# A change to a kernel

A Trainium2 kernel in raw Bass. Each change is traced through the code before it is run; then its result is given, and at the end why.

## The inputs

From the reference program:

~~~python
D_MODEL = 1024
BATCH = 1
SEQ = 1024
DEPTH = 1
CHUNK = 64
HEAD_DIM = 64
EPS = 1e-6
ROPE_THETA = 10000.0
A_HEADS = 4
A_LEFT_CHUNKS = 8
A_BAND = (A_LEFT_CHUNKS + 1) * CHUNK
REL_CLIP = 128
B_HEADS = 4
IDX_HEADS = 4
IDX_DIM = 64
TOPK_MAX = 256
Q_BLOCK = 128
C_WIDTH = 512
C_BLOCKS = 8
C_BLOCK_DIM = C_WIDTH // C_BLOCKS
C_CONV = 4
LRU_C = 8.0
N_BRANCH = 3
A_WIDTH = A_HEADS * HEAD_DIM
B_WIDTH = B_HEADS * HEAD_DIM
MIX_WIDTH = A_WIDTH + B_WIDTH + C_WIDTH
D_FF = -(-8 * D_MODEL // (3 * 256)) * 256
IN_SPLITS = (A_WIDTH, A_WIDTH, A_WIDTH,
             B_WIDTH, B_WIDTH, B_WIDTH,
             IDX_HEADS * IDX_DIM, IDX_DIM, IDX_HEADS,
             C_WIDTH, C_WIDTH,
             N_BRANCH * D_MODEL)
D_IN = sum(IN_SPLITS)
DEPTH_2 = 2
GRID_W = 64
CTX_LEN = 256
NEG = -1e30
ROPE_DIM = 64
A_HEADS_2 = 8
A_KV_HEADS = 2
A_HEAD_DIM = ROPE_DIM
A_WINDOW = 128
B_HEAD_DIM = ROPE_DIM
C_HEADS = 4
C_Q_RANK = 256
C_KV_RANK = 128
C_NOPE_DIM = 128
C_ROPE_DIM = ROPE_DIM
def setup_inputs(seed=0):
    out = dict(first_inputs(seed))
    for name, value in second_inputs(seed + 1).items():
        if name != "x":
            out[name + "_2"] = value
    return out
def setup_inputs(seed=0):
    import zlib
    import numpy as np
    out = dict(_drawn_inputs(seed))
    spreads = {}
    factors = {'g_mix': 4.74,
     'qk_gain_a': 8.0,
     'rel_bias': 8.0,
     'qk_gain_b': 8.0,
     'g_idx_k': 8.0,
     'conv_b': 2.806,
     'lru_ba': 8.0,
     'lru_bx': 8.0,
     'b_gate': 8.0,
     'g_ffn': 3.933,
     'ev_norm_g_2': 8.0,
     'ev_b_ada_2': 3.501,
     'ev_a_sink_2': 8.0,
     'ev_b_lambda_2': 8.0,
     'ev_b_subln_g_2': 8.0,
     'od_norm_g_2': 8.0,
     'od_b_ada_2': 5.267,
     'od_c_q_norm_g_2': 8.0,
     'od_c_kv_norm_g_2': 8.0,
     'od_d_rpb_2': 64.0,
     'final_norm_g_2': 9.018}
    for name, (base, spread) in spreads.items():
        noise = np.random.default_rng([zlib.crc32(name.encode()), seed]).standard_normal(out[name].shape)
        drawn = base * np.exp(spread * noise) if base else spread * noise
        out[name] = jnp.asarray(drawn.astype(out[name].dtype))
    for name, factor in factors.items():
        out[name] = (out[name] * factor).astype(out[name].dtype)
    return out
~~~

## The kernel

This version passes the check below. Parts that the changes do not touch are left out, as marked.

~~~python
import functools
import numpy as np
import concourse.bass as bass
from concourse import mybir
F = mybir.dt.float32
R = mybir.dt.float32r
ACT = mybir.ActivationFunctionType
ALU = mybir.AluOpType
AX = mybir.AxisListType
P = 128
T = 1024
TC = 1280
# ... lines 13 to 20 left out
def weight_tiles():
    tiles = [("ikw", 8, 68), ("iq0", 8, 128), ("iq1", 8, 128)]
# ... lines 23 to 29 stand in the diff
        tiles += [(f"{x[0]}v{x[1]}", 8, 128)]
        if n < 3:
# ... lines 32 to 66 left out
    at, out = 0, {}
# ... lines 68 to 71 left out
VECS = [("g_mix", 8), ("aq_g", 1), ("ak_g", 1), ("bq_g", 1), ("bk_g", 1), ("ik_g", 1), ("conv_w", 16),
        ("conv_b", 4), ("lru_ba", 4), ("lru_bx", 4), ("lam", 4), ("b_gate", 24), ("g_ffn", 8),
# ... lines 74 to 80 stand in the diff
        out[name] = (at, n)
        at += n
# ... lines 83 to 89 left out
class Lane:
# ... lines 91 to 93 left out
    def says(self, signal, key):
        signal.count += signal.by
        if signal.by == 1:
            self.n += 1
            who, n = self.name, self.n
            self.newest = (signal, key)
        else:
            who, n = signal, signal.count
        signal.table[key] = (signal.count, who, n, dict(self.seen))
        return signal.sem, signal.by
    def wait_ge(self, signal, key):
        if key not in signal.known:
            assert not self.e.real, key
            return
        count, who, n, past = signal.known[key]
        if self.seen.get(who, 0) >= n:
            return
        if self.e.real:
            self.e.engine.wait_ge(signal.sem, count)
        for x, m in past.items():
            if self.seen.get(x, 0) < m:
                self.seen[x] = m
        self.seen[who] = n
    def fence(self, at, wait=True):
# ... lines 118 to 122 left out
class Chip:
    def __init__(self, engine=None):
        self.engine, self.real = engine or self, engine is not None
    def count(self, *a, **k):
        return self
    then_inc = matmul = transpose = activation = copy = mul = dma_start = tensor_tensor = tensor_scalar = count
# ... lines 129 to 132 left out
        self.nc, self.at, self.n, self.marks = nc, (nc.sbuf_base + 63) // 64 * 64, 0, []
# ... lines 134 to 146 left out
        self.at = self.marks.pop()
    def over(self, at):
        self.marks.append(self.at)
        self.at = at
        return _Over(self)
class _Over:
    def __init__(self, mem):
        self.mem = mem
    def __enter__(self):
        return self.mem
    def __exit__(self, *a):
        self.mem.at = self.mem.marks.pop()
class Step:
    def __init__(self, kind, **what):
        self.kind = kind
        self.what = {name: list(x) if isinstance(x, list) else x for name, x in what.items()}
    def __getitem__(self, name):
        return self.what.get(name)
# ... lines 165 to 171 stand in the diff
        made = {name: Signal(nc, name) for name in SIGNALS}
        self.all = list(made.values())
        (self.eps, self.lin, self.mean, self.swap, self.tok, self.qk, self.turn, self.pv, self.idx, self.lrum, self.mod, self.peak, self.cross, self.side, self.rows,
# ... lines 175 to 181 stand in the diff
        self.ring = [Signal(nc, f"ring{n}", 16) for n in range(RING)]
        self.out = Signal(nc, "out", 16)
        self.all += self.move + self.gate_store + self.raw + self.ring + [self.out]
    def again(self):
        for s in self.all:
            s.again()
class Plan:
    def __init__(self, nc, S):
        self.nc, self.S, self.steps, self.n = nc, S, [], 0
        self.PS = nc.alloc_psum_tensor("PS", [P, 4096], F)
        self.bank_free = [[] for _ in range(8)]
# ... lines 193 to 199 left out
    def add(self, kind, **what):
        self.steps.append(Step(kind, **what))
    def bank(self, b):
        return self.PS[:, 512 * b:512 * b + 512]
# ... lines 204 to 211 left out
    def move(self, out, in_, after=(), on="pool"):
        n = self.id()
        if on == "act":
            slot = self.gate_stores % GATE_STORES
            self.gate_stores += 1
            signal, before = self.S.gate_store[slot], self.gates_moved[slot]
            self.gates_moved[slot] = (signal, n)
        else:
            slot = self.moves % MOVES
            self.moves += 1
            signal, before = self.S.move[slot], self.moved[slot]
# ... lines 223 to 231 left out
        self.jobs, self.left, self.done = jobs, steps, 0
    def pull(self, n):
        for _ in range(n):
# ... lines 235 to 239 left out
        for _ in self.jobs:
# ... lines 241 to 253 left out
class Attention:
    def __init__(self, p, mem, s_banks, pt_banks, o_banks, fill_banks, E, second=(), two=False, plain=False):
        self.p, self.S = p, p.S
# ... lines 257 to 268 left out
    def use(self, E, free=()):
# ... lines 270 to 331 left out
    def queue(self, u):
# ... lines 333 to 359 left out
        def multiply(g, r, there):
            last = g == len(groups) - 1
            h, l = ([None if x is None else x[:, 256 * i:256 * i + 256] for i in range(2)] for x in (self.pth[r], self.ptl[r]))
            if two:
                rows = [slice(64 * i, 64 * i + 64) for i in range(2)]
# ... lines 365 to 375 left out
            if last:
                out, rows, gate, free = u["evac"]
# ... lines 378 to 389 left out
    def both(self, fronts):
# ... lines 391 to 404 left out
        halves.sort(key=lambda x: (x["t"], x["h"]))
        passes = whole + halves
        first, last, written = {}, {}, {}
# ... lines 408 to 502 left out
class Crossed:
    def __init__(self, p, mem, ring, o_banks, fill_banks, np=4):
        self.p, self.S, self.PS = p, p.S, p.PS
        self.ring, self.o_banks, self.fill_banks = ring, o_banks, fill_banks
        self.P = [mem([P, 2, 512]) for _ in range(np)]
        self.acc = [mem([P, 2, 512]) for _ in range(2)]
        self.scratch = mem([P, 3, 512])
        self.U, self.L, self.G = (self.scratch[:, i, :] for i in range(3))
# ... lines 511 to 513 left out
        self.nr = self.nx = 0
# ... lines 515 to 527 left out
        r, at, free = self.next_ring()
        n = self.p.id()
        parts, ops = [], []
# ... lines 531 to 540 left out
    def tops(self, mm, m, after, m_free, mw=None, mc=None, sinks=(), sink=None, p_=None, ph=None, pl=None):
        r, at, free = self.next_ring()
        n = self.p.id()
        S = self.S
        rows = mm.shape[1]
# ... lines 546 to 553 left out
        r, at, free = self.next_ring()
# ... lines 555 to 565 left out
        for c, w, L, X in masks:
# ... lines 567 to 600 left out
        self.before = [(self.S.lo, ("x", x["n"]))]
    def gather(self, x, q0, qn, values, first, last, after, one=None, extra=None):
# ... lines 603 to 615 left out
        free = [t for b in self.o_banks for t in self.p.bank_free[b]] if first else []
        self.p.add("gather", x=x["n"], lead=lead, sums=sums, there=there, free=free, after=list(after))
        self.last_pv = (self.S.pv, ("x", x["n"]))
    def settle(self, w, gate=None, gate_there=(), y=None, y_free=(), then=None):
# ... lines 620 to 622 left out
        U, L, G = self.U[:, 0:w], self.L[:, 0:w], self.G[:, 0:w]
        parts = [(L, o[1]), (U, o[0])]
# ... lines 625 to 672 left out
def schedule(nc, S, w, vec_d, cst_d, tab_d, xT, ctxT, biasA, biasD, lruw, out):
    W_AT, _ = weight_offsets()
    V_AT, NVEC = offsets(VECS)
    C_AT, NCST = offsets(CONSTS)
    p = Plan(nc, S)
    mem = Memory(nc)
    PS, bank, bank_free, take, move = p.PS, p.bank, p.bank_free, p.take, p.move
# ... lines 680 to 696 left out
    rc, lam_t, nsink, epst = small[:, 0:32], small[:, 32:40], small[:, 40:48], small[:, 48:49]
    mods = {kind: (mem([P, 24, 2]), mem([P, 8, 2])) for kind in ("ev", "od")}
    csil = mem([P, 16])
    def vc(name, i=0, n=1):
        a = V_AT[name][0] + i
        return vec[:, a:a + n]
    def cc(name, r=P, n=None):
        a, m = C_AT[name]
        return cst[0:r, a:a + (n or m)]
    ident = cc("ident")
    p.ident, p.nsink, p.lam_t, p.vc = ident, nsink, lam_t, vc
    order = [x for x in weight_tiles() if x[0][:2] not in ("ea", "oa")]
# ... lines 709 to 711 left out
    parts = {}
    def w_load(upto):
        while st["load"] < min(upto, len(order)):
# ... lines 715 to 718 left out
            p.add("wload", i=i, out=raw[s][:, 0:kt * m], in_=w[at:at + P * kt * m].rearrange("(p c) -> p c", p=P),
                  signal=S.raw[s], free=raw_free[s])
# ... lines 721 to 738 left out
        _, kt, m = order[i]
# ... lines 740 to 750 left out
    def linear_steps(name, rhs, chunks, evac, rows=P, banks=None, ahead=2, ks=None):
# ... lines 752 to 766 left out
        for _ in linear_steps(*args, **kw):
            pass
    def two_sets(jobs, first, then, side, **kw):
        for name, rhs, evac in jobs:
# ... lines 771 to 773 left out
        for _ in steps:
# ... lines 775 to 783 left out
        done = 0
# ... lines 785 to 801 left out
    def split(hi, lo, src, after=()):
# ... lines 803 to 810 left out
        def add(self, c, x, tn, after=()):
            self.flush()
            r = self.rs[c][:, 0:tn]
            n = p.id()
            if c not in self.t:
                p.add("square", n=n, x=x, q=r, r=None, after=list(after))
                self.t[c] = [(S.square, n)]
                return
            i = self.n % len(self.sq)
            self.n += 1
            p.add("square", n=n, x=x, q=self.sq[i][:, 0:tn], r=None, after=list(after) + self.free[i])
            self.behind = n, c, i, r, self.sq[i][:, 0:tn]
# ... lines 823 to 828 left out
    def norm_bufs(ns, nr, nt, pieces=None):
# ... lines 830 to 832 left out
    def roots(b, tiles, after, width=1, eps=True, at_=None):
# ... lines 834 to 838 left out
        p.add("cols", n=n, parts=[(o[:, width * y:width * y + width], terms) for y, terms in enumerate(tiles)],
              after=list(after), free=bank_free[b])
        p.add("root", n=n, rs=d, ps=o, eps=epst[:, 0:1] if eps else None, free=rc_free[s] if at_ is None else [])
        bank_free[b] = [(S.root, n)]
        return n, d, s, width, at_ is None
    def spread(b, of, y0, tn, m=P):
        n, d, s, width, shared = of
        parts = []
# ... lines 847 to 860 left out
        for _ in norm_steps(out_events, *args, **kw):
            pass
        return out_events
    def norm_steps(out_events, src, kt, ones, chunks, g, shift, ready, hi, lo, bufs, sums=None, only=None, own=None):
# ... lines 865 to 877 left out
        def rest_of():
            m, key, how = low.pop(0)
# ... lines 880 to 907 left out
        evac.events = events
# ... lines 909 to 912 left out
    def post(items, bufs, between=None, after=()):
# ... lines 914 to 916 left out
        for w0 in range(0, len(work), deep):
# ... lines 918 to 923 left out
            normed = [c for c in batch if c["gain"] is not None]
# ... lines 925 to 927 left out
                c["of"] = roots(take(), by_tiles(c["x"], c["tn"], heads(c["rows"])), [(S.square, n)], c["rows"] // 64)
# ... lines 929 to 936 left out
            for c in batch:
                if c["swap"]:
                    b = take()
                    o = bank(b)[0:c["rows"], 0:c["tn"]]
                    cos, sin = (tabs[0:c["rows"], i, c["t0"]:c["t0"] + c["tn"]] for i in range(2))
# ... lines 942 to 948 left out
            last = []
# ... lines 950 to 960 left out
        for _ in token_major_steps(z, tiles, parts_, z_events, None, out_t):
# ... lines 962 to 975 left out
    def post_steps(items, bufs, banks, done):
        free = [[] for _ in bufs]
        work = [(it, t0, tn) for it in items for t0, tn in it[1]]
        for w0 in range(0, len(work), len(bufs)):
# ... lines 980 to 983 left out
            normed = [c for c in batch if c["gain"] is not None]
# ... lines 985 to 990 left out
                c["of"] = roots(take(banks), by_tiles(c["x"], c["tn"], heads(P)), [c["sq"]], 2)
# ... lines 992 to 1000 left out
            for c in batch:
                if c["swap"]:
                    b = take(banks)
                    o = bank(b)[:, 0:c["tn"]]
                    cos, sin = (tabs[:, a, c["t0"]:c["t0"] + c["tn"]] for a in range(2))
# ... lines 1006 to 1014 left out
        for n, _ in enumerate(main):
# ... lines 1016 to 1019 left out
    def y_store(j, yt, n, after=()):
        return move(y_d[j][:, 0:n], yt[:, 0:n], after)
    with mem:
        mem([P, 7872])
        low_end = mem.at
        X = mem([P, 8, T])
        bufs = [norm_bufs(2, 1, 3) for _ in CH1]
        ld, blam = mem([P, 64]), mem([P, 256])
    t_c = [move(vec[:, :], vec_d[:, 0:NVEC]), move(cst[:, :], cst_d)]
    t_x = {(k, t0): move(X[:, k, t0:t0 + tn], xT[k][:, t0:t0 + tn]) for t0, tn in CH1 for k in range(8)}
    t_blam = move(blam[:, :], vec_d[:, NVEC:NVEC + 256])
    t_tab = move(tabs[:, :, :], tab_d[0].rearrange("a p t -> p a t"))
    p.add("begin", eps=epst[:, :], after=t_c)
    w_load(NRAW)
    with mem:
# ... lines 1035 to 1060 stand in the diff
            lambda k: [t_x[k, CH1[c][0]]], lambda k, t0, tn: Hh[:, k, t0:t0 + tn], lambda k, t0, tn: Hl[:, k, t0:t0 + tn],
            (bufs[c][0], {c: bufs[c][1][0]}, bufs[c][2], bufs[c][3]), sums, [c], take)
# ... lines 1063 to 1070 left out
    p.add("cond", csil=csil[:, :], cond=vc("cond", 0, 16))
    first = first_norm(0, first_sums(0))
# ... lines 1073 to 1075 left out
    m_fetch(RING, [t_x[7, 0]])
    finish(first)
    with mem:
        score = [mem([P, 128 * (b + 1)]) for b in range(8)]
        with mem:
            z = [mem([P, T]) for _ in range(3)]
            assert mem.at <= low_end
            iqh, iql = [mem([P, T], R) for _ in range(2)], [mem([P, T], R) for _ in range(2)]
            ikh, ikl = mem([P, T], R), mem([P, T], R)
            tmp = [mem([P, 512]) for _ in range(8)]
# ... lines 1086 to 1092 stand in the diff
                gens.append(linear_steps(name, h_rhs, CH1, e_, rows=r, ahead=3 - j))
                ev.append(e_.events)
            ik, q0, q1 = gens
            def steps_of(g, n):
                for _ in range(n):
# ... lines 1098 to 1106 stand in the diff
            steps_of(q1, 4)
            finish(second)
            normed = [t for k in range(8) for t in h_ready[k, 512]]
            steps_of(q1, 4)
            p.add("ready", on="dve", after=[t_tab])
            p.add("ready", on="pool", after=[t_tab] + normed)
            p.add("ready", on="act", after=normed)
            items = {"k": (z[2], 64, vc("ik_g"), ikh, ikl, ev[0]), "q0": (z[0], P, None, iqh[0], iql[0], ev[1]),
# ... lines 1115 to 1135 left out
            def begin(name, c):
# ... lines 1137 to 1140 left out
                cos, sin = (tabs[0:rows_, a, t0:t0 + tn] for a in range(2))
                n = t_of["rot", name, c] = p.id()
                p.add("rotate", n=n, o=bank(b)[0:rows_, 0:tn], swap=cc("swap32", rows_, rows_), z=zz[0:rows_, t0:t0 + tn],
                      cos=cos, sin=sin, x=x, y=y, after=t_of.get((name, c), events[c:c + 1]), free=bank_free[b],
# ... lines 1145 to 1170 left out
            steps_of(q1, 4)
            begin("k", 0)
            begin("k", 1)
# ... lines 1174 to 1191 stand in the diff
                  ident=ident[64:68, 64:68], wi=wi[:, :, :], after=ev[0], free=bank_free[b])
            bank_free[b] = [(S.score, "wi")]
            p.add("ready", on="pe", after=qk_t + [d1, d2])
            r_free = [[], []]
            nr = 0
            for b in range(2, 8):
                n = 128 * (b + 1)
                sc = score[b]
                for h in range(4):
# ... lines 1201 to 1205 left out
                    p.add("index", n=m, parts=[(PS[:, 512 * s0 + c0:512 * s0 + c0 + min(512, n - c0)],
# ... lines 1207 to 1209 left out
                          ps=PS[:, 512 * s0:512 * s0 + n], relu=relu[nr % 2][:, 0:n], wi=wi[:, b, h:h + 1], sc=sc[:, :],
                          free=free, free_relu=r_free[nr % 2], h=h, b=b, edge=sc[0:64, n - 64:n])
                    for x_ in banks:
# ... lines 1213 to 1222 stand in the diff
            c8, nc8, sa, sb_, sc_, sd_ = (mem([P, 4]) for _ in range(6))
            p.add("decay", lam=vc("lam", 0, 4), c8=c8[:, :], nc8=nc8[:, :], sa=sa[:, :], sb=sb_[:, :], sc=sc_[:, :],
# ... lines 1225 to 1232 left out
            gl = [mem([P, T]) for _ in range(4)]
            gate = [mem([P, T]) for _ in range(2)]
# ... lines 1235 to 1247 stand in the diff
                modulate()
            def lru_conv(c):
                p.add("conv", c=c, gl=gl[c][:, :], gl_done=gl_t[c], u=u[:, :], x=[xc[c][:, j:j + T] for j in range(4)],
                      w=[vc("conv_w", 4 * j + c) for j in range(4)], b=vc("conv_b", c), x_done=xc_t[c])
# ... lines 1252 to 1267 left out
            for n_g in range(24):
                d, i, x = n_g // 3, n_g % 3, n_g % 2
                gd, gf, g_t = gate[x], g_free[x], []
                def ev_s(o, t0, tn, done):
                    n = p.id()
                    p.add("sigmoid", n=n, d=gd[:, t0:t0 + tn], o=o, bias=vc("b_gate", 8 * i + d),
                          after=[done] + gf)
                    g_t.append((S.evac, n))
                    return [(S.evac, n)]
# ... lines 1277 to 1295 stand in the diff
            yt = zv
            qh, ql, kh, kl = (mem([P, T], R) for _ in range(4))
# ... lines 1298 to 1392 left out
    with mem:
# ... lines 1394 to 1404 left out
        for d in range(8):
            get, kt, release, event = w_get(f"wb{d}")
            for c, (t0, tn) in enumerate(CH1):
                for place, (i, k0, k1) in enumerate(((2, 4, 8), (0, 0, 2), (1, 2, 4))):
                    b = take()
                    key = (f"wb{d}", c, i)
# ... lines 1411 to 1425 left out
    with mem:
        X = mem([P, 8, TC])
# ... lines 1428 to 1454 left out
        def modulated(kind, bufs, sums, only):
            m_, g_ = mods[kind]
# ... lines 1457 to 1515 left out
        mod, gs = mods["ev"]
# ... lines 1517 to 1521 left out
    with mem:
        at = Crossed(p, mem, [(0, 1), (2, 3)], (4, 5), [6, 7])
# ... lines 1524 to 1540 left out
        def turned(z, events):
# ... lines 1542 to 1544 left out
            for t0, tn in CH1:
                n = p.id()
                cos, sin = (tabs[:, a, t0:t0 + tn] for a in range(2))
# ... lines 1548 to 1558 left out
        for n, _ in enumerate(steps):
# ... lines 1560 to 1577 left out
        row_free, m_free = [], []
# ... lines 1579 to 1611 left out
        for j in range(4):
# ... lines 1613 to 1645 left out
            m_free = [stored]
# ... lines 1647 to 1678 left out
        ev = {}
# ... lines 1680 to 1720 left out
        done = []
        for _ in next_steps(CHE, {"k": "fk0"}, None):
            pass
        for _ in weave(next_steps(CHE, {"v": "fv0"}, None), rotate_steps("k", done), 2):
# ... lines 1725 to 1821 left out
    with mem:
        X = mem([P, 8, TC])
# ... lines 1824 to 1839 left out
        mod, gs = mods["od"]
# ... lines 1841 to 1845 left out
        at = Attention(p, mem, [[0, 1], [2, 3]], [4, 5], [6], [7], [mem([P, T]) for _ in range(6)], two=True)
# ... lines 1847 to 1917 left out
    with mem:
# ... lines 1919 to 1966 left out
        with mem.over(h_at):
# ... lines 1968 to 1993 left out
            def rotated_steps(i, banks, turned_t):
# ... lines 1995 to 1999 left out
                for t0, tn in CH1:
                    n = p.id()
                    cos, sin = (tabs[:, a, t0:t0 + tn] for a in range(2))
# ... lines 2003 to 2080 left out
    with mem.over(h_at):
        mem([P, TC])
        late = [(mem([P, T], R), mem([P, T], R)) for _ in range(4)]
        X = mem([P, 8, T])
# ... lines 2085 to 2095 left out
        def final_steps(c):
            t0, tn = CH1[c]
            sums.flush()
            of = roots(take(), by_tiles(rs[c], tn, cc("o1024")[:, 0:1]), sums.t[c])
# ... lines 2100 to 2111 left out
    pe.e.engine.matmul(o, L[0], X[0], start=start, stop=False)
    pe.e.engine.matmul(o, L[0], X[1], start=False, stop=False)
    return pe.e.engine.matmul(o, L[1], X[0], start=False, stop=stop)
def tensor_program(pe, p):
    S, e, PS, ident = p.S, pe.e.engine, p.PS, p.ident
    for s in p.steps:
# ... lines 2118 to 2128 left out
        elif s.kind == "lin":
# ... lines 2130 to 2136 left out
            if s["last"]:
                m.then_inc(*pe.says(S.lin, s["key"]))
# ... lines 2139 to 2147 left out
        elif s.kind == "rows":
# ... lines 2149 to 2153 left out
            m.then_inc(*pe.says(S.rows, s["n"]))
# ... lines 2155 to 2168 left out
        elif s.kind == "wi":
# ... lines 2170 to 2173 left out
            for i, z in enumerate(s["blocks"]):
                m = e.transpose(PS[:, s["out"] + 4 * i:s["out"] + 4 * i + 4], z, s["ident"])
            m.then_inc(*pe.says(S.idx, "wi"))
        elif s.kind == "index":
            for ev in s["free"]:
                pe.wait_ge(*ev)
            for o, q, k in s["parts"]:
                m = matmul3(pe, o, q, k, True, True)
# ... lines 2182 to 2191 stand in the diff
            for ev in s["free"]:
                pe.wait_ge(*ev)
# ... lines 2194 to 2232 left out
        elif s.kind == "peak":
# ... lines 2234 to 2237 left out
            last = len(s["parts"]) - 2
            for i, (o, q, k) in enumerate(s["parts"]):
                m = e.matmul(o, q, k, start=True, stop=True)
                if i >= last:
                    m.then_inc(*pe.says(S.peak, (s["n"], i - last)))
# ... lines 2243 to 2247 left out
        elif s.kind == "cross":
# ... lines 2249 to 2252 left out
            last = len(s["passes"]) - 2
            for i, (o, L, X, start, stop) in enumerate(s["passes"]):
                m = e.matmul(o, L, X, start=start, stop=stop)
                if i >= last:
                    m.then_inc(*pe.says(S.cross, (s["n"], i - last)))
# ... lines 2258 to 2270 left out
def scalar_program(act, p):
    S, e = p.S, act.e.engine
    for s in p.steps:
# ... lines 2274 to 2285 left out
        elif s.kind == "move" and s["on"] == "act":
# ... lines 2287 to 2290 left out
            e.dma_start(s["out"], s["in_"]).then_inc(*act.says(s["signal"], n))
        elif s.kind == "wprep":
# ... lines 2293 to 2295 left out
            e.copy(s["hi"], s["src"]).then_inc(*act.says(S.hi, ("w", s["i"])))
        elif s.kind == "split":
            for ev in s["after"]:
                act.wait_ge(*ev)
            e.copy(s["hi"], s["src"]).then_inc(*act.says(S.hi, n))
# ... lines 2301 to 2309 left out
        elif s.kind == "normed":
            act.wait_ge(S.scale, n)
            if s["sh"] is None:
                e.copy(s["hi"], s["q"]).then_inc(*act.says(S.hi, n))
            else:
                e.activation(s["hi"], s["q"], ACT.Identity, bias=s["sh"]).then_inc(*act.says(S.hi, n))
        elif s.kind == "copy":
            for ev in s["after"]:
                act.wait_ge(*ev)
            if s["scale"] == 1.0:
                e.copy(s["d"], s["o"]).then_inc(*act.says(S.evac, n))
# ... lines 2321 to 2330 left out
        elif s.kind == "ffnu":
# ... lines 2332 to 2334 left out
            e.copy(s["hi"], s["x"]).then_inc(*act.says(S.hi, n))
# ... lines 2336 to 2339 left out
        elif s.kind == "lambda":
            act.wait_ge(S.lru, ("lambda", 1))
            e.activation(s["lam"][:, 4:6], s["lam"][:, 2:4], ACT.Exp).then_inc(*act.says(S.lruact, "lambda"))
        elif s.kind == "index":
            act.wait_ge(S.idx, n)
# ... lines 2345 to 2350 stand in the diff
            act.wait_ge(S.lru, "abs")
            e.activation(s["sb"], s["sb"], ACT.Exp, scale=-1.0).then_inc(*act.says(S.lruact, "decay"))
# ... lines 2353 to 2383 left out
        elif s.kind == "turn" and s["on"] == "act":
# ... lines 2385 to 2387 left out
            e.copy(s["h"], s["src"]).then_inc(*act.says(S.hi, ("pt", s["u"], s["g"])))
# ... lines 2389 to 2401 left out
        elif s.kind == "tops":
# ... lines 2403 to 2406 left out
            if s["sink"] is not None:
                act.wait_ge(S.evac, (n, "m"))
                e.activation(s["p"], s["m"].bitcast(F), ACT.Exp, bias=s["sink"]).then_inc(*act.says(S.exp, (n, "sink")))
                act.wait_ge(S.exp, (n, "sink"))
                e.copy(s["ph"], s["p"]).then_inc(*act.says(S.hi, (n, "sink")))
# ... lines 2412 to 2417 left out
        elif s.kind == "settle":
# ... lines 2419 to 2421 left out
            for i, (d, o) in enumerate(s["parts"]):
                e.copy(d, o).then_inc(*act.says(S.evac, (n, i)))
# ... lines 2424 to 2433 left out
def vector_program(dve, p):
    S, e = p.S, dve.e.engine
    for s in p.steps:
# ... lines 2437 to 2445 left out
                dve.wait_ge(*ev)
# ... lines 2447 to 2452 stand in the diff
        elif s.kind == "split":
# ... lines 2454 to 2485 left out
        elif s.kind == "rotated":
            dve.wait_ge(S.cos, n)
# ... lines 2488 to 2494 left out
        elif s.kind == "lambda":
            lam, bl = s["lam"], s["blam"]
            dve.wait_ge(*s["after"])
            for i in range(2):
                if i:
                    dve.wait_ge(S.lru, ("lambda", 0))
                e.tensor_tensor_reduce(s["ld"], bl[2 * i], bl[2 * i + 1], 1.0, 0.0, ALU.mult, ALU.add,
                                       lam[:, 2 + i:3 + i]).then_inc(*dve.says(S.lru, ("lambda", i)))
            dve.wait_ge(S.lruact, "lambda")
            e.tensor_tensor(lam[:, 0:1], lam[:, 4:5], lam[:, 5:6], ALU.subtract).then_inc(*dve.says(S.lru, ("lambda", 2)))
            dve.wait_ge(S.lru, ("lambda", 2))
            e.tensor_scalar(lam[:, 1:2], lam[:, 0:1], 0.8 - 0.6, -1.0, ALU.add, ALU.mult)
            e.tensor_scalar(s["nsink"], s["sink"], -1.0, None, ALU.mult).then_inc(*dve.says(S.lru, "lambda"))
# ... lines 2508 to 2546 left out
        elif s.kind == "decay":
            lam, sa, sb, sc, sd = s["lam"], s["sa"], s["sb"], s["sc"], s["sd"]
            e.tensor_scalar(sa, lam, -1.0, None, ALU.mult).then_inc(*dve.says(S.lru, "minus"))
            dve.wait_ge(S.lru, "minus")
            e.tensor_tensor(sb, sa, lam, ALU.max).then_inc(*dve.says(S.lru, "abs"))
# ... lines 2552 to 2589 left out
        elif s.kind == "scan":
# ... lines 2591 to 2602 left out
            for ev in s["free"]:
                dve.wait_ge(*ev)
# ... lines 2605 to 2611 stand in the diff
                e.scalar_tensor_tensor(out=gs, in0=m, scalar=1.0, in1=s["g"], op0=ALU.add,
                                       op1=ALU.mult).then_inc(*dve.says(S.lru, ("gs", kind, x)))
        elif s.kind == "gain":
            e.tensor_scalar(s["out"], s["g"], 0.125, None, ALU.mult).then_inc(*dve.says(S.scale, ("gain", s["of"])))
        elif s.kind == "gain8":
            e.tensor_scalar(s["out"], s["g"], 1.0 - (0.8 - 0.6), None, ALU.mult).then_inc(*dve.says(S.scale, "gain8"))
        elif s.kind == "edges":
# ... lines 2619 to 2621 left out
            m.then_inc(*dve.says(S.bias, s["key"]))
            dve.wait_ge(S.bias, s["key"])
        elif s.kind == "inner":
            for ev in s["after"]:
                dve.wait_ge(*ev)
            e.tensor_copy(s["out"], s["b"]).then_inc(*dve.says(S.bias, (n, "copy")))
            dve.wait_ge(S.bias, (n, "copy"))
# ... lines 2629 to 2631 left out
        elif s.kind == "merge":
            key = s["key"]
            dve.wait_ge(S.lin, key)
            dve.wait_ge(*s["gate_there"])
            if s["place"] == 0:
                for ev in s["free"]:
                    dve.wait_ge(*ev)
                e.tensor_tensor(s["mg"], s["o"], s["gate"], ALU.mult).then_inc(*dve.says(S.merge, (key, "x")))
            else:
                if s["place"] == 2:
                    dve.wait_ge(S.merge, ((key[0], key[1], 0), "sum"))
                e.tensor_tensor(s["t"], s["o"], s["gate"], ALU.mult).then_inc(*dve.says(S.merge, (key, "x")))
                dve.wait_ge(S.merge, (key, "x"))
                e.tensor_tensor(s["mg"], s["mg"], s["t"], ALU.add).then_inc(*dve.says(S.merge, (key, "sum")))
# ... lines 2646 to 2695 left out
                e.tensor_scalar(bound, bound, p.nsink[:, f["sink"]:f["sink"] + 1], None,
                                ALU.min).then_inc(*dve.says(S.max, (n, "bound")))
# ... lines 2698 to 2724 left out
                e.tensor_scalar(rs, rs, total0, p.lam_t[:, 1:2], ALU.mult, ALU.mult).then_inc(*dve.says(S.norm, (n, "lam")))
# ... lines 2726 to 2786 left out
        elif s.kind == "added":
# ... lines 2788 to 2790 left out
            for i, (d, a, b) in enumerate(s["ops"]):
                last = i == len(s["ops"]) - 1
# ... lines 2793 to 2799 left out
                e.scalar_tensor_tensor(out=s["L"], in0=s["t"], scalar=1.0, in1=s["L"], op0=ALU.add,
                                       op1=ALU.mult).then_inc(*dve.says(S.norm, (n, "gate")))
# ... lines 2802 to 2805 left out
        elif s.kind == "times":
            U, L, of = s["U"], s["L"], s["of"]
# ... lines 2808 to 2831 left out
def gpsimd_program(pool, p):
    S, e = p.S, pool.e.engine
    for s in p.steps:
# ... lines 2835 to 2851 left out
        elif s.kind == "wprep" and s["on"] == "pool":
            pool.wait_ge(S.hi, ("w", s["i"]))
            e.tensor_tensor(s["lo"], s["src"], s["hi"].bitcast(F), ALU.subtract).then_inc(*pool.says(S.lo_g, ("w", s["i"])))
        elif s.kind == "rotate":
# ... lines 2856 to 2858 left out
            e.tensor_tensor(s["x"], s["z"], s["cos"], ALU.mult).then_inc(*pool.says(S.cos, n))
        elif s.kind == "xpad":
            for x in s["xc"]:
                m = e.memset(x, 0.0)
            m.then_inc(*pool.says(S.pad, "xc"))
        elif s.kind == "soft1":
            f = s["f"]
            if f["pad_at"]:
# ... lines 2867 to 2870 left out
                m.then_inc(*pool.says(S.pad, f["n"]))
        elif s.kind == "colmask":
            pool.wait_ge(*s["after"])
            e.tensor_tensor(s["b"], s["b"], s["m"], ALU.add).then_inc(*pool.says(S.colmask, n))
def sync_program(sp, p):
    S, e = p.S, sp.e.engine
    for s in p.steps:
        if s.kind == "wload":
            for ev in s["free"]:
                sp.wait_ge(*ev)
            e.dma_start(s["out"], s["in_"]).then_inc(*sp.says(s["signal"], ("w", s["i"])))
        elif s.kind == "eload":
            for ev in s["free"]:
                sp.wait_ge(*ev)
            e.dma_start(s["out"], s["in_"]).then_inc(*sp.says(s["signal"], ("ea", s["n"])))
# ... lines 2886 to 2891 left out
    S = Signals(nc)
    p = schedule(nc, S, *io)
    fences = {}
    for _ in range(4):
        S.again()
        tensor_program(Lane("PE", Chip(), fences), p)
# ... lines 2898 to 2905 left out
            tensor_program(Lane("PE", Chip(e), fences), p)
# ... lines 2907 to 2925 left out
def constants():
    p = np.arange(P)
# ... lines 2928 to 2932 left out
    j = np.arange(384)
    out["win"] = np.where(np.abs(p[:, None] - j[None, :] + 128) <= 128, 0.0, NEG)
# ... lines 2935 to 2940 stand in the diff
    inv = f(1) / (10000.0 ** e.astype(np.float64)).astype(f)
    t = np.arange(T)
    ang = (t.astype(f)[:, None] * inv[None, :]).astype(f)
    ang1 = np.concatenate([ang, ang], axis=1)
    inv2 = (10000.0 ** (-np.arange(16) / 16)).astype(f)
# ... lines 2946 to 2948 left out
    d = np.arange(64)
# ... lines 2950 to 2954 left out
def layout(inp):
# ... lines 2956 to 2958 left out
    aq, ak, av, bq, bk, bv, iq, ik, iw, cx, cy, gtw = np.split(wi, cuts, axis=1)
    ev = np.split(i["ev_w_in_2"][0], np.cumsum([512, 128, 128, 512, 512, 512]), axis=1)
    od = np.split(i["od_w_in_2"][0], np.cumsum([256, 128, 64, 512, 512, 512]), axis=1)
# ... lines 2962 to 2965 left out
    parts = {}
    def cols(a, j):
        return a[:, 128 * j:128 * j + 128]
# ... lines 2969 to 2989 left out
    for d in range(8):
        for n in range(3):
            parts[f"gt{n}_{d}"] = cols(gtw, 8 * n + d)
        for n, a in (("wb", i["w_branch"][0]), ("wo", i["w_out"][0]), ("eo", eo),
                     ("oo", i["od_w_out_2"][0]), ("eg", eg), ("og", od[6])):
            parts[f"{n}{d}"] = cols(a, d)
# ... lines 2996 to 2999 left out
    for f in range(DFF // 128):
# ... lines 3001 to 3008 stand in the diff
        w[a:a + P * kt * m] = parts[name].reshape(kt, P, m).transpose(1, 0, 2).reshape(-1)
    def two(v):
        return np.concatenate([v, v])[:, None]
    vecs = {
# ... lines 3013 to 3016 left out
        "lam": columns(i["lru_lambda"][0]), "b_gate": columns(i["b_gate"][0]), "g_ffn": columns(i["g_ffn"][0]),
# ... lines 3018 to 3036 left out
    lru = np.zeros((P, 4, 2, P), np.float32)
# ... lines 3038 to 3057 left out
~~~

## The check

Each version is built for the chip and then run in the instruction-level simulator with its race detector on. The run must end, and the outputs must be finite and agree with the reference within bounds. A version can fail by a data race, a semaphore race, a deadlock, NaN or inf, wrong values, a read of memory that it has not written, or a refusal by the build. The simulator fills memory that was never written with NaN and refuses most reads of bytes that still belong to an earlier tile.

## Change 1, to the kernel above

~~~diff
--- before.py
+++ after.py
@@ -23,7 +23,7 @@
     for j in range(4):
         tiles += [(f"cx{j}", 8, 128), (f"cy{j}", 8, 128)]
     tiles += [(f"gt{i}_{d}", 8, 128) for d in range(8) for i in range(3)]
-    tiles += [(f"{x}{m}", 8, 128) for x in ("ea", "oa") for m in range(24)]
+    tiles += [(f"{x}{m}", 2, 512) for x in ("ea", "oa") for m in range(24)]
     tiles += [("aq0", 8, 128), ("ak0", 8, 128)]
     pairs = ["a0", "a1", "b0", "b1"]
     for n, x in enumerate(pairs):
@@ -74,7 +74,7 @@
         ("ev_g", 8), ("ev_b", 24), ("sink", 8), ("sinkT", 4), ("subln", 1), ("od_g", 8), ("od_b", 24),
         ("qn_g", 2), ("kvn_g", 1), ("fin_g", 8), ("cond", 16), ("blam", 256)]
 CONSTS = [("ident", 128), ("o1024", 128), ("o64", 128), ("o256", 128), ("o128", 128), ("swap32", 128),
-          ("win", 384), ("col", 64)]
+          ("win", 384), ("col", 64), ("pick", 2)]
 def offsets(table):
     at, out = 0, {}
     for name, n in table:
@@ -165,7 +165,7 @@
 SIGNALS = ["eps", "lin", "mean", "swap", "tok", "qk", "turn", "pv", "idx", "lrum", "mod", "peak", "cross", "side", "rows",
            "evac", "hi", "square", "root", "shift", "exp", "gateact", "lruact",
            "lo", "sumsq", "recip", "scale", "rot", "addx", "merge", "max", "norm", "score", "topk", "lru", "bias", "outd",
-           "lo_g", "cos", "pad", "scaled", "colmask", "outg"]
+           "lo_g", "cos", "pad", "scaled", "colmask", "outg", "modt", "clear"]
 MOVES, GATE_STORES, RING = 12, 4, 2
 class Signals:
     def __init__(self, nc):
@@ -175,7 +175,7 @@
          self.evac, self.hi, self.square, self.root, self.shift, self.exp, self.gateact, self.lruact,
          self.lo, self.sumsq, self.recip, self.scale, self.rot, self.addx, self.merge, self.max, self.norm, self.score,
          self.topk, self.lru, self.bias, self.outd,
-         self.lo_g, self.cos, self.pad, self.scaled, self.colmask, self.outg) = self.all
+         self.lo_g, self.cos, self.pad, self.scaled, self.colmask, self.outg, self.modt, self.clear) = self.all
         self.move = [Signal(nc, f"move{n}", 16) for n in range(MOVES)]
         self.gate_store = [Signal(nc, f"gate_store{n}", 16) for n in range(GATE_STORES)]
         self.raw = [Signal(nc, f"raw{n}", 16) for n in range(2)]
@@ -1035,26 +1035,43 @@
         whi.append(mem([P, 1024], R))
         wlo.append(mem([P, 1024], R))
         ring = [mem([P, T]) for _ in range(RING)]
-    m_bank = {"ev": 6, "od": 7}
-    m_all = [(kind, m_) for kind in ("ev", "od") for m_ in range(24)]
-    m_next, m_fetched = [0], [0]
+        m_rows = mem([P, 512])
+        assert mem.at <= low_end - 3 * 4 * T
+    m_all = [(kind, c, r) for kind in ("ev", "od") for c in range(6) for r in range(2)]
+    m_next, m_fetched, m_held, m_free = [0], [0], [], []
+    p.add("modclear", d=bank(7))
     def m_fetch(upto, after=()):
         while m_fetched[0] < min(upto, 48):
             n = m_fetched[0]
-            kind, m_ = m_all[n]
-            at_ = W_AT[f"{kind[0]}a{m_}"][0]
+            kind, c, r = m_all[n // 2]
+            at_ = W_AT[f"{kind[0]}a{4 * c + 2 * r + n % 2}"][0]
             p.add("eload", n=n, out=ring[n % RING][:, :], in_=w[at_:at_ + P * 1024].rearrange("(p c) -> p c", p=P),
-                  signal=S.ring[n % RING], free=list(after) + [(S.mod, m_all[n - RING])] * (n >= RING))
+                  signal=S.ring[n % RING], free=list(after) + [(S.mod, m_all[(n - RING) // 2])] * (n >= RING))
             m_fetched[0] += 1
-    def modulate(last=False):
+    def m_turn():
+        while m_held:
+            key, rows = m_held.pop()
+            at_ = 3072 + (48 if key[0] == "od" else 0) + 8 * key[1]
+            p.add("modt", key=key, parts=[(PS[:, at_ + 2 * i:at_ + 2 * i + 2], rows[:, 128 * i:128 * i + 128]) for i in range(4)],
+                  pick=cc("pick"))
+            m_free[:] = [(S.modt, key)]
+    def modulate(last=False, rows_free=()):
         n = m_next[0]
         m_next[0] += 1
-        kind, m_ = m_all[n]
-        at_ = 512 * m_bank[kind] + 2 * m_
-        p.add("mod", of=kind, m=m_, L=[ring[n % RING][:, 128 * k:128 * k + 128] for k in range(8)],
-              o=PS[:, at_:at_ + 2], csil=csil, after=(S.ring[n % RING], ("ea", n)))
+        m_turn()
+        kind, c, r = m_all[n]
+        parts_ = []
+        for i in range(4):
+            k, x = 4 * r + i, (2 * n + i // 2) % RING
+            parts_.append((PS[32 * i:32 * i + 2, 3584:4096], csil[:, 2 * k:2 * k + 2], ring[x][:, 512 * (i % 2):512 * (i % 2) + 512]))
+        p.add("mod", key=m_all[n], parts=parts_, first=r == 0, free=bank_free[7] if r == 0 else [],
+              after=[(S.ring[(2 * n + i) % RING], ("ea", 2 * n + i)) for i in range(2)])
+        if r:
+            p.add("modrows", key=(kind, c), done=(S.mod, m_all[n]), d=m_rows[:, :], o=bank(7), free=list(m_free) + list(rows_free))
+            bank_free[7] = [(S.evac, ("mod", kind, c))]
+            m_held.append(((kind, c), m_rows))
         if not last:
-            m_fetch(n + 1 + RING)
+            m_fetch(2 * (n + 1) + RING)
     def first_norm(c, sums=None):
         return norm_steps(
             h_ready, lambda k, t0, tn: X[:, k, t0:t0 + tn], 8, cc("o1024"), CH1, lambda k, _: vc("g_mix", k), None,
@@ -1086,7 +1103,9 @@
             relu = [mem([P, T]) for _ in range(2)]
             wi = mem([P, 8, 4])
             late_ring = [mem([P, T]) for _ in range(RING)]
-            late_end = mem.at
+            mem([P, 160])
+            rows_at = mem.at
+            late_rows = mem([P, 512])
             gens, ev = [], []
             for j, (name, r) in enumerate((("ikw", 68), ("iq0", P), ("iq1", P))):
                 e_ = copy_to(lambda t0, tn, j=j, r=r: z[(2, 0, 1)[j]][0:r, t0:t0 + tn])
@@ -1098,9 +1117,8 @@
                     next(g)
             late_sums = first_sums(1)
             second = first_norm(1, late_sums)
-            for _ in range(3):
-                steps_of(ik, 2)
-                modulate()
+            steps_of(ik, 6)
+            modulate()
             steps_of(ik, 2)
             steps_of(q0, 8)
             next(second)
@@ -1174,18 +1192,17 @@
             begin("q0", 1)
             finish(q1)
             modulate()
+            p.add("lambda", blam=[blam[:, 64 * i:64 * i + 64] for i in range(4)], ld=ld[:, :], lam=lam_t, after=t_blam,
+                  sink=vc("sink", 0, 8), nsink=nsink[:, :])
             k_t = end("k", 0) + end("k", 1)
             d1 = move(ikh[64:128, :], ikh[0:64, :], k_t)
             d2 = move(ikl[64:128, :], ikl[0:64, :], k_t)
             begin("q1", 1)
-            modulate()
-            modulate()
             end("q0", 1)
             modulate(last=True)
             end("q1", 1)
-            modulate(last=True)
-            ring = late_ring
-            m_fetch(m_next[0] + RING, normed + [(S.mod, m_all[m_next[0] - 1])])
+            ring, m_rows = late_ring, late_rows
+            m_fetch(2 * m_next[0] + RING, normed + [(S.mod, m_all[m_next[0] - 1])])
             b = take()
             o = PS[:, 512 * b:512 * b + 32].rearrange("p (a c) -> p a c", c=4)
             p.add("wi", blocks=[z[2][64:68, 128 * i:128 * i + 128] for i in range(8)], out=512 * b, o=o,
@@ -1213,10 +1230,8 @@
                         bank_free[x_] = [(S.evac, m)]
                     r_free[nr % 2] = [(S.score, (b, h))]
                     nr += 1
-                    if nr % 3 == 0:
-                        modulate(nr > 18)
-            p.add("lambda", blam=[blam[:, 64 * i:64 * i + 64] for i in range(4)], ld=ld[:, :], lam=lam_t, after=t_blam,
-                  sink=vc("sink", 0, 8), nsink=nsink[:, :])
+                    if nr % 4 == 0:
+                        modulate(nr == 24, [(S.lru, "lambda")])
             p.fence(False)
         with mem:
             m8 = [mem([P, 8]) for _ in range(2)]
@@ -1235,13 +1250,14 @@
             p.add("xpad", xc=[xc[c][:, 0:3] for c in range(4)])
             u, i_, a_, th = (mem([P, T]) for _ in range(4))
             ring = [mem([P, T]) for _ in range(RING)]
-            m_fetch(m_next[0] + RING, [(S.mod, m_all[m_next[0] - 1])])
+            m_rows = mem([P, 512])
+            assert m_rows is not late_rows and mem.at == rows_at + 2048
+            m_fetch(2 * m_next[0] + RING, [(S.mod, m_all[m_next[0] - 1])])
             xc_t, gl_t = [], []
             for c in range(4):
                 e1 = copy_to(lambda t0, tn: xc[c][:, 3 + t0:3 + t0 + tn])
                 linear(f"cx{c}", h_rhs, CH1, e1)
                 xc_t.append(e1.events + [(S.pad, "xc")])
-                modulate()
                 e1 = copy_to(lambda t0, tn: gl[c][:, t0:t0 + tn])
                 linear(f"cy{c}", h_rhs, CH1, e1)
                 gl_t.append(e1.events)
@@ -1277,19 +1293,20 @@
                 if n_g == LRU_AT[0]:
                     lru_conv(0)
                 for n, _ in enumerate(linear_steps(f"gt{i}_{d}", h_rhs, CH1, ev_s)):
-                    if n == 7:
+                    if n == 7 and n_g % 2 == 0 and m_next[0] < len(m_all):
                         modulate()
                 g_free[x] = [move(g_d[8 * i + d], gd[:, :], g_t, on="act")]
                 if n_g in LRU_AT:
                     lru_scan(LRU_AT.index(n_g))
             st["lo"] = "dve"
-            for kind in ("ev", "od"):
-                b, (mod, gs) = m_bank[kind], mods[kind]
-                o = PS[:, 512 * b:512 * b + 48].rearrange("p (a c) -> p a c", c=2)
+            m_turn()
+            for n, kind in enumerate(("ev", "od")):
+                mod, gs = mods[kind]
+                o = PS[:, 3072 + 48 * n:3072 + 48 * n + 48].rearrange("p (a c) -> p a c", c=2)
                 bb = vc(f"{kind}_b", 0, 24).rearrange("p (a c) -> p a c", c=1).to_broadcast([P, 24, 2])
                 p.add("mods", of=kind, mod=mod[:, :, :], o=o, b=bb,
                       gs=[(gs[:, :, s], mod[:, 8:16, s]) for s in range(2)], g=vc(f"{kind}_g", 0, 8))
-                bank_free[b] = [(S.lru, ("mods", kind))]
+                bank_free[6] = [(S.lru, ("mods", kind))]
             p.fence(False)
         with mem:
             zq, zk, zv = (mem([P, T]) for _ in range(3))
@@ -2182,10 +2199,19 @@
             m.then_inc(*pe.says(S.idx, s["n"]))
         elif s.kind == "mod":
             pe.wait_ge(S.gateact, "cond")
-            pe.wait_ge(*s["after"])
-            for k in range(8):
-                m = e.matmul(s["o"], s["L"][k], s["csil"][:, 2 * k:2 * k + 2], start=k == 0, stop=k == 7)
-            m.then_inc(*pe.says(S.mod, (s["of"], s["m"])))
+            pe.wait_ge(S.clear, "mod")
+            for ev in s["after"]:
+                pe.wait_ge(*ev)
+            for ev in s["free"]:
+                pe.wait_ge(*ev)
+            for o, L, X in s["parts"]:
+                m = e.matmul(o, L, X, start=s["first"], stop=not s["first"])
+            m.then_inc(*pe.says(S.mod, s["key"]))
+        elif s.kind == "modt":
+            pe.wait_ge(S.evac, ("mod",) + s["key"])
+            for o, L in s["parts"]:
+                m = e.matmul(o, L, s["pick"], start=True, stop=True)
+            m.then_inc(*pe.says(S.modt, s["key"]))
         elif s.kind == "lrugate":
             pe.wait_ge(S.lru, ("u", s["c"], 3))
             pe.wait_ge(*s["after"])
@@ -2345,6 +2371,11 @@
             for ev in s["free_relu"]:
                 act.wait_ge(*ev)
             e.activation(s["relu"], s["ps"], ACT.Relu).then_inc(*act.says(S.evac, n))
+        elif s.kind == "modrows":
+            act.wait_ge(*s["done"])
+            for ev in s["free"]:
+                act.wait_ge(*ev)
+            e.copy(s["d"], s["o"]).then_inc(*act.says(S.evac, ("mod",) + s["key"]))
         elif s.kind == "cond":
             e.activation(s["csil"], s["cond"], ACT.Silu).then_inc(*act.says(S.gateact, "cond"))
         elif s.kind == "decay":
@@ -2447,6 +2478,8 @@
         elif s.kind == "ready" and s["on"] == "dve":
             for ev in s["after"]:
                 dve.wait_ge(*ev)
+        elif s.kind == "modclear":
+            e.memset(s["d"], 0.0).then_inc(*dve.says(S.clear, "mod"))
         elif s.kind == "wprep" and s["on"] == "dve":
             dve.wait_ge(S.hi, ("w", s["i"]))
             e.tensor_tensor(s["lo"], s["src"], s["hi"].bitcast(F), ALU.subtract).then_inc(*dve.says(S.lo, ("w", s["i"])))
@@ -2605,7 +2638,7 @@
             e.tensor_tensor(s["yc"], s["th"], s["gl"], ALU.mult).then_inc(*dve.says(S.lru, ("y", c)))
         elif s.kind == "mods":
             kind = s["of"]
-            dve.wait_ge(S.mod, (kind, 23))
+            dve.wait_ge(S.modt, (kind, 5))
             e.tensor_tensor(s["mod"], s["o"], s["b"], ALU.add).then_inc(*dve.says(S.lru, ("mods", kind)))
             dve.wait_ge(S.lru, ("mods", kind))
             for x, (gs, m) in enumerate(s["gs"]):
@@ -2935,6 +2968,7 @@
     c = np.arange(64)
     cs = np.clip(p % 64 - 8, 0, 48)[:, None]
     out["col"] = np.where((c[None, :] >= cs) & (c[None, :] < cs + 16), 0.0, NEG)
+    out["pick"] = (p[:, None] % 32 == np.arange(2)[None, :]) * 1.0
     cst = np.concatenate([out[n] for n, _ in CONSTS], axis=1).astype(np.float32)
     f = np.float32
     e = np.arange(0, 64, 2, dtype=f) / f(64)
@@ -3001,8 +3035,9 @@
         parts[f"fg{f}"] = cols(fi, f)
         parts[f"fu{f}"] = cols(fi[:, DFF:], f)
     for m in range(24):
-        parts[f"ea{m}"] = cols(i["ev_w_ada_2"][0], m)
-        parts[f"oa{m}"] = cols(i["od_w_ada_2"][0], m)
+        c, r = m // 4, m % 4
+        for n, a in (("ea", i["ev_w_ada_2"][0]), ("oa", i["od_w_ada_2"][0])):
+            parts[f"{n}{m}"] = a[256 * r:256 * r + 256, 512 * c:512 * c + 512]
     at, total = weight_offsets()
     w = np.empty(total, np.float32)
     for name, (a, kt, m) in at.items():
~~~

### Trace

1. The hunks, in order.
- Tiles `ea`/`oa` become (2, 512), still 1024 floats a partition.
- Constant `pick` [P, 2] is added.
- Signals `modt` and `clear` are added, in two hunks.
- `m_rows` [P, 512] plus an assert; `m_all` has 24 entries; `modclear` on bank 7; `m_fetch` and `modulate` are rewritten, `m_turn` is added; partial sums go to bank 7, results to bank 6.
- `late_rows` behind a pad of 160; `late_end` is removed.
- Three `modulate()` calls become one.
- `lambda` moves earlier; three calls are dropped; `m_rows = late_rows`.
- Index loop: a call every 4 trips, with `rows_free=[(S.lru, "lambda")]`.
- LRU scope: a third `m_rows`, an assert, one call dropped per trip.
- Gate loop: calls on even `n_g`; a final `m_turn`; `mods` reads PS columns 3072 to 3167.
- PE: new `mod` and `modt`. ScalarE: `modrows`. VectorE: `modclear`, and `mods` waits on `S.modt`.
- Host: `pick` and the new weight blocks.

2. Do the calls add up to 24? In the old code the first phase has 3 + unseen + 1 + 2 + 1 + 1, the index loop 24/3 = 8, the cx/cy loop 4·2 = 8, the gate loop 24. The total must be 48, so the first phase is 8 and the unseen count is 0. The new code has 1 + 1 + 1 = 3 (n = 0, 1, 2), then 6 in the index loop (n = 3 to 8), 4 in the cx/cy loop (n = 9 to 12), and even `n_g` supplies n = 13 to 23 by `n_g` = 20, the guard stopping the twelfth. The sum is 24.

3. Fetches and ring slots. The first `m_fetch(RING, ...)` loads 0 and 1. Call n waits on loads 2n and 2n+1, in slots 0 and 1. After n = 0, `m_fetch(4)` loads 2 and 3, each with `free` = `m_all[0]`. Call n = 2 is `last`; the late ring gets `m_fetch(2*3+2)`, loads 6 and 7, after `normed` and mod `m_all[2]`. Call n = 8 is `last` (`nr == 24`); `m_fetch(20)` loads 18 and 19 into the third ring. Call n = 22 loads 46 and 47, and the cap of 48 ends it. Each overwrite of a slot waits for the `mod` that read it; that signal sits on the last matmul, and the Trainium skill page "TensorE: Matmul & The Clock Gate" states that matmuls complete in program order.

4. Values. Load 2n+j is tile `4c + 2r + j`, rows 256(2r+j) onward, laid out as two 128-row blocks of 512 columns. Part i reads `ring[i // 2]` half `i % 2`, so its row block is 2(2r + i//2) + i%2 = 4r + i = k, matching `csil[:, 2k:2k+2]`. Partition 32i+s of bank 7 holds blocks i and 4+i for condition s. `modt` contracts `rows[:, 128i:...]` with `pick`, which sums partitions s, 32+s, 64+s, 96+s. The output column is 3072 + 8c + 2i = 3072 + 2m with m = 4c+i for ev, and 48 higher for od, which is the layout `mods` reads.

5. Are the operands legal, and does accumulation hold? Outputs start at partitions 0, 32, 64, 96, each 512 fp32 wide, one bank. The Trainium skill page "PSUM — Partial Sum Buffer" says a start clears bits for the bank only on the quadrants written, and that column tiles may share a bank. The four starts at r = 0 touch four separate quadrants, and r = 1 adds onto set bits. The unwritten partitions hold the zeros of `modclear`, which `pe.wait_ge(S.clear, "mod")` orders, so `pick` multiplies no NaN. Each `modt` matmul has start and stop and clears bits in bank 6, not data. `take` is left out; the old code already held banks 6 and 7 until `mods`.

6. Bank 7 and `m_rows` in steady state. `modrows` waits on `done`; the next r = 0 `mod` waits on `bank_free[7]`; `modt` waits on the evac key; the next `modrows` waits on `m_free`. Closed by those four waits. After n = 23, `bank_free[7]` names the last copy. `mods` for ev reads bank 6 while od results could be written, but VectorE's od step waits `(S.modt, ("od", 5))`, and the ev step waits only `("ev", 5)`, signalled at n = 12. Could ev `mods` read bank 6 while a later od `modt` writes it? VectorE reaches `mods` after the `lru_scan` steps of the gate loop and any weight preparation placed on it; `LRU_AT` and those waits are left out.

7. That suspicion, followed with numbers. The `modt` for od chunk 4 (n = 21, `n_g` = 16) is issued at n = 22 (`n_g` = 18). The copy for od chunk 5 is at n = 23 (`n_g` = 20), and its `modt` comes from the `m_turn()` after the loop, behind all gate matmuls on PE. It waits only on `(S.evac, ("mod", "od", 5))` and writes columns 3072+48+40 = 3160 to 3167, all 128 partitions. The ev `mods` step comes after it in the plan and reads columns 3072 to 3119 of the same bank. Its sole printed wait before that read is `dve.wait_ge(S.modt, (kind, 5))` with kind ev. No plan step lies between that `modt` and the ev `mods`, so VectorE has no wait covering it: any signal VectorE saw earlier comes from steps planned before that `modt`. In the other direction PE's `modt` waits on nothing from VectorE. The old code kept ev in bank 6 and od in bank 7. The same PSUM page states that two engines on one bank and quadrant collide even at disjoint columns. A PE write and a VectorE read of bank 6 are unordered.

8. The `m_rows` switches. Call n = 2 turns the held first `m_rows` before the switch; in the assert `mem.at <= low_end - 3 * 4 * T` the base cancels. The first buffer is written at n = 1 by ScalarE, after `normed`; `score[7]` overlays those bytes. `late_rows` is first written at n = 3 after `(S.lru, "lambda")`, which the moved `lambda` step precedes. ScalarE's wait for `("lambda", 1)` depends only on `t_blam` and earlier VectorE steps, so no cycle shows. The copy at n = 7 is turned at n = 8; the third buffer shares the address of `late_rows` by the assert `mem.at == rows_at + 2048`, and n = 9 waits on `m_free` from that turn. The sizes behind that assert are partly left out.

9. Weighing. Counts, slots, values and accumulation close. The ev read of bank 6 against the final od `modt` is unordered in the printed code on every schedule, different bytes but the same bank and quadrants; whether it is reported rests on the detector treating the bank as the unit. The two asserts and a matmul output at partition 96 are lesser risks that would show at build. The forecast is a PSUM bank conflict on bank 6.

Verdict before the run: it fails with a data race (chance of passing: 27 in 100).

### Result

The version failed with a data race.

~~~text
PsumBankConflict: PSUM bank conflict (core 0): PE WRITE(PS) and the earlier DVE READ(PS) both use PSUM bank 6, partitions 0-31, and nothing orders them: the earlier instruction is DVE instruction #569 and engine PE is only synchronized with DVE instructions through #568.
Prior Instruction I-23525 : DVE TensorTensor out=[dt.float32@m12_61_set:[[48, 128], [1, 48]]] in=[dt.float32@PS_set+3072:[[4096, 128], [1, 48]], dt.float32@m8_57_set+85:[[181, 128], [1, 24], [0, 2]]] op=AluOpType.add  update:S[lru]++1
Current Instruction I-2526 :  PE Matmult out=[dt.float32@PS_set+3160:[[4096, 128], [1, 2]]] in=[dt.float32@m9_58_set+1216:[[1218, 128], [1, 2]], dt.float32@m95_144_set:[[512, 128], [1, 128]]] start_tensor_calc=True stop_tensor_calc=True tile_size=(128, 128) tile_position=(0, 0) 
~~~

## Trying a fix

Step 7 found this. DVE instruction #569 is the ev `mods` add, reading 48 columns at PS+3072; PE I-2526 is the final od `modt`, writing at 3160. Both use bank 6. Before reading, ev `mods` must wait for `("od", 5)`, the last `modt`.

~~~diff
--- before.py
+++ after.py
@@ -2639,5 +2639,5 @@
         elif s.kind == "mods":
             kind = s["of"]
-            dve.wait_ge(S.modt, (kind, 5))
+            dve.wait_ge(S.modt, ("od", 5))
             e.tensor_tensor(s["mod"], s["o"], s["b"], ALU.add).then_inc(*dve.says(S.lru, ("mods", kind)))
             dve.wait_ge(S.lru, ("mods", kind))
~~~

Both `mods` steps now read bank 6 only after its last `modt` completes, and TensorE completes matmuls in order. No cycle shows: that `modt` waits for the ScalarE copy of od chunk 5 and is planned before either `mods` step. The signal key and its count already exist, and no space is added. The remaining risk is a second fault hidden behind this one, likely in the overlaid `m_rows` buffers or the left-out bank choices. Chance of passing: 83 in 100.

The patched version passed the check.

The run confirms that the changed wait removes the conflict; the patched version was not run on a chip. It cures the fault and gives up only the freedom of ev `mods` to read before the last `modt`. The try's "must wait" is too strong: planning ev `mods` before that `modt`, which would wait on it, or separate banks would also order or part the pair. The `m_rows` remark guesses at left-out lines.

## Why change 1 failed

The deciding rule is in the Trainium skill page "PSUM — Partial Sum Buffer": a TensorE write and a VectorE read of one bank and quadrant collide even at disjoint columns. Before the change `m_bank = {"ev": 6, "od": 7}` kept the two results in separate banks, so a wait on each result's own producer was enough. A chip would be harmed where the two overlap in time: by that page the run ends with a collision error and the reader can get wrong data (not run).

The trace in hindsight. The forecast was right, by the real cause, and step 7 decided it.

The run settles step 9's doubts: the detector counts by bank, and both asserts and the output at partition 96 built. The patched version, with the one changed wait, passes, so the simulator raises nothing on steps 2 to 5 or 8. Steps 5 (`take`), 6 (`LRU_AT`) and 8 (assert sizes) rested on left-out lines and said so.

To carry over. When a change moves two results from separate PSUM banks into different columns of one bank, check that each access by one engine is ordered against every access by another engine to that bank and quadrant, the last matmul that writes there included; a wait on the result's own producer alone may not be enough.
